# A change to a kernel

A Trainium2 kernel in Tile. Each change is traced through the code before it is run; then its result is given, and at the end why.

## The inputs

From the reference program:

~~~python
D_MODEL = 1024
BATCH = 1
SEQ = 512
DEPTH = 1
D_MIX = D_MODEL
HEAD_DIM = 64
N_Q_HEADS = 8
N_KV_HEADS = 2
Q_PER_KV = N_Q_HEADS // N_KV_HEADS
D_ATTN = N_Q_HEADS * HEAD_DIM
D_CONV = D_MIX - D_ATTN
CONV_WIDTH = 31
WINDOW = 128
BLOCK = 128
N_BUCKETS = 32
MAX_EXACT = N_BUCKETS // 2
MAX_DISTANCE = 128
D_FF = int(math.ceil(8 * D_MODEL / 3 / 256) * 256)
EPS = 1e-6
D_Q = N_Q_HEADS * HEAD_DIM
D_KV = N_KV_HEADS * HEAD_DIM
D_IN = D_Q + 2 * D_KV + 2 * D_CONV
A_GROUPS = 4
A_GROUP_DIM = 128
A_WIDTH = A_GROUPS * A_GROUP_DIM
CHUNK = 128
N_HEADS = 4
HEAD_DIM_2 = 128
B_WIDTH = N_HEADS * HEAD_DIM_2
KV_LATENT = 256
ROT_DIM = HEAD_DIM_2 // 4
IDX_HEADS = 4
IDX_DIM = 64
IDX_ROT = IDX_DIM // 4
TOPK_MAX = 256
Q_BLOCK = 128
ROPE_THETA = 500000.0
N_BRANCHES = 2
PEER_HEADS = 8
PEER_KEY_DIM = 256
PEER_HALF = PEER_KEY_DIM // 2
N_KEYS = 128
N_EXPERTS = N_KEYS * N_KEYS
PEER_TOPK = 16
PEER_BLOCK = 128
IN_WIDTH = sum(SPLITS)
_drawn_inputs = setup_inputs
def setup_inputs(seed=0):
    out = dict(first_inputs(seed))
    for name, value in second_inputs(seed + 1).items():
        if name != "x":
            out[name + "_2"] = value
    return out
def setup_inputs(seed=0):
    import zlib
    import numpy as np
    out = dict(_drawn_inputs(seed))
    spreads = {}
    factors = {'conv_ln_b': 3.159,
     'attn_sinks': 7.174,
     'norm1_g_2': 5.615,
     'v_norm_g_2': 25.198,
     'v_norm_b_2': 24.584,
     'spatial_b_2': 2.785,
     'kv_norm_g_2': 8.0,
     'q_norm_g_2': 8.0,
     'k_norm_g_2': 8.0,
     'norm2_g_2': 56.396}
    for name, (base, spread) in spreads.items():
        noise = np.random.default_rng([zlib.crc32(name.encode()), seed]).standard_normal(out[name].shape)
        drawn = base * np.exp(spread * noise) if base else spread * noise
        out[name] = __import__('jax').numpy.asarray(drawn.astype(out[name].dtype))
    for name, factor in factors.items():
        out[name] = (out[name] * factor).astype(out[name].dtype)
    return out
~~~

## The kernel

This version passes the check below. Parts that the changes do not touch are left out, as marked.

~~~python
import math
from contextlib import ExitStack
import numpy as np
import concourse.bass as bass
import concourse.tile as tile
from concourse import mybir
from concourse._compat import with_exitstack
F32 = mybir.dt.float32
F32R = mybir.dt.float32r
F16 = mybir.dt.float16
BF16 = mybir.dt.bfloat16
I32 = mybir.dt.int32
U32 = mybir.dt.uint32
AF = mybir.ActivationFunctionType
OP = mybir.AluOpType
AX = mybir.AxisListType
PSUM = bass.MemoryType.PSUM
DRAM = bass.MemoryType.DRAM
EPS = 1e-6
NEG = -1.0e30
GBUFS = 4
R_US = 2.1
TOP_US = 4.0
G1_US = 0.9
G_US = 2.4
NSPILL = 100
N_PE_TAPS = (0, 0, 0, 8)
N_GATE = 5
SA_BUFS = 4
CONV_US = 4.4
ATT_US = 2.0
ATT2_US = 1.0
TOPK_US = 3.2
ATT3_US = 4.0
N_HEAD = 3
N_RES = 2
N_U = 320
SPAIR = [N_HEAD + i for i in range(64 - N_HEAD) if i * NSPILL // 2 // (64 - N_HEAD) != (i + 1) * NSPILL // 2 // (64 - N_HEAD)]
SPILL = [2 * p + j for p in SPAIR for j in range(2)]
MAGIC = 1.5 * 2.0 ** 23
def _two_pi():
    c1 = 6.28125
    c2 = math.floor((2 * math.pi - c1) * 2.0 ** 19) / 2.0 ** 19
    return c1, c2, float(np.float32(2 * math.pi - c1 - c2))
TWO_PI = _two_pi()
PI_LO = float(np.nextafter(np.float32(math.pi), np.float32(0)))
@with_exitstack
def tile_layers(ctx: ExitStack, tc: tile.TileContext, A: dict, out: bass.AP):
    nc = tc.nc
    V, S, T, G = nc.vector, nc.scalar, nc.tensor, nc.gpsimd
    def pool(name, bufs=1, stack=ctx, **kw):
        return stack.enter_context(tc.tile_pool(name=name, bufs=bufs, **kw))
    consts = pool("consts")
    keep = pool("keep")
    ring = pool("ring")
    small = pool("small", bufs=4)
    ps = pool("ps", bufs=4, space=PSUM)
    def bank(tag):
        return ps.tile([128, 512], F32, tag=tag, name="bank_" + tag)
    h = [keep.tile([128, 1024], F32, name=f"h{tb}") for tb in range(4)]
    nc.sync.dma_start(h[0], A["x"][0, 0:128, :])
    cst = consts.tile([128, CST_W], F32)
    nc.sync.dma_start(h[1], A["x"][0, 128:256, :])
    ident = cst[:, C_ID:C_ID + 128]
    neghalf = consts.tile([128, 16], F32)
    G.memset(neghalf, -0.5)
    ones = consts.tile([128, 128], F32)
    G.memset(ones, 1.0)
    oneD = consts.tile([128, 128], F32)
    G.memset(oneD, 1.0 / 512)
    gvec = A["gvec"]
    def bcast_row(pl, src, off, n, name):
        t = pl.tile([128, n], F32, name=name)
        nc.scalar.dma_start(t, bass.AP(tensor=src.tensor, offset=src.offset + off, ap=[[0, 128], [1, n]]))
        return t
    cos = consts.tile([128, 4, 48], F32, name="cos")
    sin = consts.tile([128, 4, 48], F32, name="sin")
    def rope_tables():
        with ExitStack() as st:
            wk = pool("rope", stack=st)
            pi32 = wk.tile([128, 4], I32, name="pi32")
            nc.gpsimd.dma_start(pi32, A["positions_2"].rearrange("o (b p) -> p (o b)", p=128), allow_slow_non_contiguous=True)
            pf = wk.tile([128, 4], F32, name="pf")
            V.tensor_copy(pf, pi32)
            ang = wk.tile([128, 4, 48], F32, name="ang")
            inv = cst[:, C_INV:C_INV + 48]
            V.tensor_tensor(ang, pf[:, :, None].to_broadcast([128, 4, 48]), inv[:, None, :].to_broadcast([128, 4, 48]), op=OP.mult)
            nr = wk.tile([128, 4, 48], F32, name="nr")
# ... lines 89 to 97 left out
    pace = [None]
    lead = [None]
    normed = [None]
    turned = [None]
    def order(ins):
        return tc.issue_after(ins) if ins is not None else ExitStack()
    def unit(src, n=1024, after=(None, None)):
        raw = ring.tile([128, 1024], F32, tag="raw", name="raw", bufs=4)
        nc.sync.dma_start(raw[:, :n], src[:, :n])
        hi = ring.tile([128, 1024], F32R, tag="whi", name="whi", bufs=4)
        lo = ring.tile([128, 1024], F32R, tag="wlo", name="wlo", bufs=4)
        with order(after[0]):
            lead[0] = S.copy(hi[:, :n], raw[:, :n]).ins
        with order(after[1]):
            pace[0] = V.tensor_tensor(lo[:, :n], raw[:, :n], hi[:, :n].bitcast(F32), op=OP.subtract).ins
        return hi, lo
    wt = A["wt"]
    wpos = [0]
    def next_unit(n=1024, after=(None, None)):
        u = unit(wt[wpos[0]], n, after)
        wpos[0] += 1
        return u
    def split(hi, lo, src):
        a = S.copy(hi, src).ins
        return a, V.tensor_tensor(lo, src, hi.bitcast(F32), op=OP.subtract).ins
    def mm3(o, lh, ll, rh, rl, start, stop):
        T.matmul(o, lh, rh, start=start, stop=False)
        T.matmul(o, lh, rl, start=False, stop=False)
        T.matmul(o, ll, rh, start=False, stop=stop)
    def rsqrt(ssq, scale, shape, after=None):
        r = small.tile(shape, F32, name="rstd", tag=f"rstd{shape[1]}")
        with order(after):
            V.tensor_scalar(r, ssq, scale, EPS, op0=OP.mult, op1=OP.add)
        G.tensor_tensor(r, r, neghalf[:, :shape[1]], op=OP.pow)
        return r
    def norm(wk, src, g_b, xs=None, after=(None, None)):
        ssq = small.tile([128, 1], F32, name="ssq")
        if xs is None:
            xs = wk.tile([128, 1024], F32, name="xs", tag="xs", bufs=2)
        with order(after[0]):
            S.activation(xs, src, AF.Square, accum_out=ssq)
        r = rsqrt(ssq, 1.0 / 1024, [128, 1], after[1])
        normed[0] = V.scalar_tensor_tensor(xs, src, r, g_b, op0=OP.mult, op1=OP.mult).ins
        return xs
    def to_T(xs, hi, lo, tb):
        for hf in range(2):
            pt = bank("b")
            for k in range(4):
                T.transpose(pt[:, k * 128:(k + 1) * 128], xs[:, (hf * 4 + k) * 128:(hf * 4 + k + 1) * 128], ident)
            turned[0] = split(hi[:, tb, hf * 4:hf * 4 + 4, :], lo[:, tb, hf * 4:hf * 4 + 4, :],
                              pt.rearrange("p (k t) -> p k t", k=4))
    def proj_T(u, xhi, xlo, nk=8, c0=0, o=None):
        o = bank("a") if o is None else o
        for k in range(nk):
            mm3(o, u[0][:, c0 + k * 128:c0 + (k + 1) * 128], u[1][:, c0 + k * 128:c0 + (k + 1) * 128],
                xhi[:, :, k, :], xlo[:, :, k, :], k == 0, k == nk - 1)
        return o
    def proj_tok(os, chi, clo, tbs, ntot, start_k, us, kper, ncol):
        for j, u in enumerate(us):
            for tb in tbs:
                for kk in range(kper):
                    k = start_k + j * kper + kk
                    if k >= ntot:
                        continue
                    mm3(os[tb][:, :ncol], chi(tb, k), clo(tb, k), u[0][:, kk * ncol:(kk + 1) * ncol],
                        u[1][:, kk * ncol:(kk + 1) * ncol], k == 0, k == ntot - 1)
    def proj_first(xhi, xlo, res, after=lambda i: (None, None), n=4):
        us = []
        for hf in range(2):
            for i in range(n):
                if hf == 0:
                    us.append(next_unit(after=after(i)))
                    res.append(bank("a"))
                for k in range(8):
                    mm3(res[i][:, hf * 256:(hf + 1) * 256], us[i][0][:, k * 128:(k + 1) * 128], us[i][1][:, k * 128:(k + 1) * 128],
                        xhi[:, 2 * hf:2 * hf + 2, k, :], xlo[:, 2 * hf:2 * hf + 2, k, :], k == 0, k == 7)
            yield 0.0
    def chain(*gs):
        for g_ in gs:
            yield from g_
    def zipped(*gs):
        gs = list(gs)
        while gs:
            for g_ in list(gs):
                t = next(g_, None)
                if t is None:
                    gs.remove(g_)
                else:
                    yield t
    def advance(gen, us):
        while us > 0:
            c = next(gen, None)
            if c is None:
                return 0.0
            if c == 0.0:
                return 0.0
            us -= c
        return us
    def transition(wk, src, nk, gp, gn, xhi, xlo, first, after=None, pre=None):
        hi, lo = src
# ... lines 198 to 200 left out
        ssq = [small.tile([128, 2], F32, name=f"ssqo{tb}", bufs=2) for tb in range(4)]
        def sumsq(o, tb, hf):
            S.activation(xhi[:, tb, 4 * hf:4 * hf + 4, :], o.rearrange("p (k t) -> p k t", k=4), AF.Square,
                         accum_out=ssq[tb][:, hf:hf + 1])
# ... lines 205 to 207 left out
        for tb in range(4):
# ... lines 209 to 217 left out
        for tb in range(4):
# ... lines 219 to 221 left out
            if gp is not None:
                sumsq(os1[tb], tb, 1)
                s1 = small.tile([128, 1], F32, name="ssq1")
                V.tensor_tensor(s1, ssq[tb][:, 0:1], ssq[tb][:, 1:2], op=OP.add)
                r = rsqrt(s1, 1.0 / 1024, [128, 1])
                xs = wk.tile([128, 1024], F32, name="xs", tag="xs", bufs=2)
# ... lines 228 to 241 left out
    cathi = pc.tile([128, 4, 8, 128], F32R, name="cathi")
    catlo = pc.tile([128, 4, 8, 128], F32R, name="catlo")
    stx = ExitStack()
    px1 = pool("x1", stack=stx)
    xhi = px1.tile([128, 4, 8, 128], F32R, name="xhi")
    xlo = px1.tile([128, 4, 8, 128], F32R, name="xlo")
    with ExitStack() as st:
# ... lines 249 to 251 left out
        S.activation(small.tile([128, 1], F32, name="warm"), neghalf[:, 0:1], AF.Square)
        pr = []
        first = proj_first(xhi, xlo, pr, lambda i: turned[0] if i else (None, normed[0]), 2)
        for tb in range(4):
# ... lines 256 to 262 left out
    with ExitStack() as st:
        pa = pool("b1a", stack=st)
        wk = pool("b1wk", stack=st)
        cw = pa.tile([128, 4, 34], F32, name="cw")
# ... lines 267 to 269 left out
        acc = [pa.tile([128, 512], F32, name=f"acc{c}") for c in range(4)]
        def conv(c, a_ps, g_ps):
            sg = wk.tile([128, 512], F32, name="sg", bufs=2)
            S.activation(sg, g_ps, AF.Tanh, scale=0.5)
            hc = wk.tile([128, 542], F32, name="hc", bufs=3)
# ... lines 275 to 278 left out
            if npe:
                cp = bank("b")
                last = pace[0]
                for j in range(npe):
                    dg = wk.tile([128, 128], F32, name="dg", bufs=3)
# ... lines 284 to 287 left out
            def taps():
                if not npe:
                    S.activation(ac, hc[:, 30:542], AF.Identity, bias=cw[:, c, 31:32], scale=cw[:, c, 30:31])
                for j in range(npe, 31 if npe else 30):
                    V.scalar_tensor_tensor(ac, hc[:, j:j + 512], cw[:, c, j:j + 1], ac, op0=OP.mult, op1=OP.add)
                    yield 0.7
# ... lines 294 to 302 left out
        cst1 = pt_.tile([128, 384], F32, name="cst1")
        nc.gpsimd.dma_start(cst1, A["cst1"])
        sink = pa.tile([128, 8], F32, name="sink")
        nc.gpsimd.dma_start(sink, bass.AP(tensor=A["attn_sinks"].tensor, offset=A["attn_sinks"].offset, ap=[[0, 128], [1, 8]]))
        rb = pt_.tile([32, 8], F32, name="rb")
        nc.gpsimd.dma_start(rb, A["rel_bias"])
        oh = pt_.tile([32, 383], F32, name="oh")
# ... lines 310 to 312 left out
        bsb = pt_.tile([8, 383], F32, name="bsb")
        S.copy(bsb, bps[:8, :383])
        dpool = pool("b1d", stack=st, space=DRAM)
        bdr = dpool.tile([8, 383], F32, name="bdr")
        nc.gpsimd.dma_start(bdr, bsb)
        bias = pa.tile([128, 8, 256], F32, name="bias")
# ... lines 319 to 321 left out
        for j in range(4):
            rev = pt_.tile([128, 2, 256], F32, name="rev", bufs=2)
# ... lines 324 to 330 left out
        qT = pa.tile([128, 4, 512], F32, name="qT")
        kT = pa.tile([128, 512], F32, name="kT")
        vT = pa.tile([128, 512], F32, name="vT")
# ... lines 334 to 340 left out
        vt = pa.tile([128, 4, 128], F32, name="vt")
        S.copy(vt, vps.rearrange("p (b d) -> p b d", b=4))
        def att1(b):
            k0 = 0 if b else 128
            sas = [at.tile([128, 4, 256], F32, name="sa", bufs=SA_BUFS) for _ in range(2)]
# ... lines 346 to 357 left out
            for n in range(2):
                sa, sk = sas[n], sink[:, n * 4:n * 4 + 4]
                m = small.tile([128, 4], F32, name="m")
                V.tensor_reduce(m, sa[:, :, k0:], axis=AX.X, op=OP.max)
                V.tensor_tensor(m, m, sk, op=OP.max)
                nm = small.tile([128, 4], F32, name="nm")
                V.tensor_scalar(nm, m, -1.0, None, op0=OP.mult)
                es = small.tile([128, 4], F32, name="es")
                V.tensor_tensor(es, sk, m, op=OP.subtract)
                S.activation(es, es, AF.Exp)
                den = small.tile([128, 4], F32, name="den")
# ... lines 369 to 377 left out
                for kb in kbs:
# ... lines 379 to 381 left out
                    pT = at.tile([128, 512], F32, name="pT", bufs=2)
# ... lines 383 to 388 left out
        av = chain(zipped(att1(0), att1(1)), zipped(att1(2), att1(3)))
# ... lines 390 to 414 left out
        for c in range(4):
            V.tensor_tensor(acc[c], acc[c], mu, op=OP.subtract)
            sq = wk.tile([128, 512], F32, name="sg", bufs=2)
# ... lines 418 to 420 left out
        v4 = small.tile([128, 4], F32, name="v4")
        V.tensor_reduce(v4, var[:, 0:16].rearrange("p (c b) -> p b c", c=4), axis=AX.X, op=OP.add)
        r4 = rsqrt(v4, 1.0, [128, 4])
        S.activation(small.tile([128, 1], F32, name="warm"), r4[:, 0:1], AF.Silu)
        rdg = wk.tile([128, 4, 128], F32, name="rdg")
        for tb in range(4):
# ... lines 427 to 430 left out
        for c in range(4):
            V.tensor_tensor(acc[c], acc[c], rs, op=OP.mult)
            sl = wk.tile([128, 512], F32, name="sg", bufs=2)
# ... lines 434 to 443 left out
    xhi = px2.tile([128, 4, 8, 128], F32R, name="xhi")
    xlo = px2.tile([128, 4, 8, 128], F32R, name="xlo")
# ... lines 446 to 448 left out
        transition(wk, src1, 8, 1, 2, xhi, xlo, proj_first(xhi, xlo, pr), pre=(os0, 2))
# ... lines 450 to 452 left out
    hdhi = pc.tile([128, 22, 512], F32R, name="hdhi")
    hdlo = pc.tile([128, 22, 512], F32R, name="hdlo")
    with ExitStack() as st:
        wk = pool("ffs", stack=st)
        for f in range(22):
# ... lines 458 to 462 left out
            sg = wk.tile([128, 512], F32, name="sg", bufs=2)
# ... lines 464 to 471 left out
    xhi = px3.tile([128, 4, 8, 128], F32R, name="xhi")
    xlo = px3.tile([128, 4, 8, 128], F32R, name="xlo")
# ... lines 474 to 476 left out
    def index_proj():
        us = [next_unit(870 if j < 2 else 580) for j in range(3)]
        for tb in range(4):
            ios.append(bank("a"))
            proj_tok(ios, chi, clo, [tb], 8, 0, us, 3, 290)
            if tb == 2:
                yield
        yield
# ... lines 485 to 491 left out
    yahi = b2.tile([128, 4, 4, 128], F32R, name="yahi")
    yalo = b2.tile([128, 4, 4, 128], F32R, name="yalo")
    qT2 = b2.tile([128, 4, 512], F32, name="qT2")
    kT2 = b2.tile([128, 512], F32, name="kT2")
    vv = b2.tile([128, 4, 128], F32, name="vv")
    masks = [cst[:, C_CAUS:C_CAUS + 128]] + [b2.tile([128, (b + 1) * 128], F32, name=f"mask{b}") for b in range(1, 4)]
    gts = b2.tile([128, 2 * N_GATE, 512], F32, name="gts")
# ... lines 499 to 502 left out
    idx = [pi.tile([128, 580], F32, name=f"idx{tb}") for tb in range(4)]
    kvg = bcast_row(pi, A["gsm"], 0, 256, "kvg")
    qkg = bcast_row(pi, A["gsm"], 256, 256, "qkg")
    def rope(x, tb, off, half, nh):
        r = 2 * half
        cb = cos[:, tb, off:off + r][:, None, :].to_broadcast([128, nh, r])
        sb = sin[:, tb, off:off + r][:, None, :].to_broadcast([128, nh, r])
        tc_ = wk.tile([128, nh, r], F32, name="rc", tag="rc")
        ts_ = wk.tile([128, nh, r], F32, name="rs", tag="rs")
        V.tensor_tensor(tc_, x[:, :, 0:r], cb, op=OP.mult)
        V.tensor_tensor(ts_, x[:, :, 0:r], sb, op=OP.mult)
        V.tensor_tensor(x[:, :, 0:half], tc_[:, :, 0:half], ts_[:, :, half:r], op=OP.subtract)
        V.tensor_tensor(x[:, :, half:r], tc_[:, :, half:r], ts_[:, :, 0:half], op=OP.add)
    qiT = pi.tile([128, 2, 512], F32, name="qiT")
    kiT = pi.tile([128, 512], F32, name="kiT")
    wi = pi.tile([128, 4, 4], F32, name="wi")
    def index_block(tb):
        x5 = idx[tb][:, 256:576].rearrange("p (n d) -> p n d", n=5)
        rope(x5, tb, 32, 8, 5)
        kk = wk.tile([128, 2, 64], F32, name="kk")
# ... lines 523 to 533 left out
        for h2 in range(2):
# ... lines 535 to 538 left out
            for hh in range(2):
                rl = wk.tile([128, 512], F32, name="rl", bufs=2)
# ... lines 541 to 548 left out
    for tb in range(4):
        S.copy(idx[tb][:, 0:290], ios[tb][:, :290])
    us = [next_unit(870 if j < 2 else 580) for j in range(3)]
    for tb in range(4):
# ... lines 553 to 556 left out
    def topk(b):
        sc = masks[b]
        for r_ in range(16):
            m8 = small.tile([128, 8], F32, name="m8")
            V.max(out=m8, in_=sc)
            V.match_replace(out=sc, in_to_replace=m8, in_values=sc, imm_value=-3.3e38)
            yield 2 * (60 + 128 * (b + 1)) / 960
        V.tensor_scalar(sc, sc, -3.2e38, NEG, op0=OP.is_gt, op1=OP.mult)
        yield 0.4
    def att2s():
        for b in range(4):
            yield from att2(b)
    tk = chain(topk(1), topk(2), topk(3), att2s())
    d = 0.0
    cnhi = pi.tile([128, 4, 2, 128], F32R, name="cnhi")
    cnlo = pi.tile([128, 4, 2, 128], F32R, name="cnlo")
    ukv = next_unit(512)
    for tb in range(4):
        ckv = idx[tb][:, 0:256]
        cn = wk.tile([128, 256], F32, name="cn")
        s1 = small.tile([128, 1], F32, name="ssq1")
        S.activation(cn, ckv, AF.Square, accum_out=s1)
        r = rsqrt(s1, 1.0 / 256, [128, 1])
        V.scalar_tensor_tensor(cn, ckv, r, kvg, op0=OP.mult, op1=OP.mult)
# ... lines 581 to 589 left out
    for tb in range(4):
# ... lines 591 to 595 left out
        qk = wk.tile([128, 5, 128], F32, name="qk", bufs=2)
        s5 = small.tile([128, 5], F32, name="s5")
# ... lines 598 to 606 left out
        S.activation(uTs[tb], proj_T(next_unit(), xhi, xlo, o=bank("b")), AF.Gelu_apprx_tanh)
# ... lines 608 to 619 left out
    ybhi = pat.tile([128, 4, 4, 128], F32R, name="ybhi")
    yblo = pat.tile([128, 4, 4, 128], F32R, name="yblo")
    sta = ExitStack()
    wa = pool("b2aw", stack=sta, side="right")
    def att2(b):
        n = (b + 1) * 128
        sa = wa.tile([128, 4, 512], F32, name="sa", bufs=1)
# ... lines 627 to 631 left out
        nm = small.tile([128, 4], F32, name="nm4")
        V.tensor_reduce(nm, sa[:, :, :n], axis=AX.X, op=OP.max)
        V.tensor_scalar(nm, nm, -1.0, None, op0=OP.mult)
        den = small.tile([128, 4], F32, name="den4")
# ... lines 636 to 643 left out
        for kb in range(b + 1):
# ... lines 645 to 647 left out
            pT = wa.tile([128, 512], F32, name="pT", bufs=2)
# ... lines 649 to 656 left out
    wsT = wk.tile([128, 4, 128], F32, name="wsT")
# ... lines 658 to 661 left out
    bs = wk.tile([1, 512], F32, name="bs")
# ... lines 663 to 668 left out
    for tb in range(4):
        gv = wk.tile([128, 512], F32, name=f"gv{tb}")
        S.activation(gv, vbk[tb], AF.Gelu_apprx_tanh)
        bst = small.tile([128, 6], F32, name="bst")
        V.bn_stats(bst, gv)
        mv = small.tile([128, 2], F32, name="mv")
# ... lines 675 to 677 left out
        V.tensor_tensor(gv, gv, vg, op=OP.mult)
        V.tensor_tensor(gv, gv, vb, op=OP.add)
        vn.append(gv)
    def gate(dst):
        S.activation(dst, proj_T(next_unit(), xhi, xlo), AF.Tanh, scale=0.5)
# ... lines 683 to 689 left out
        for tb in range(4):
# ... lines 691 to 693 left out
        V.tensor_tensor(uT, uT, zb, op=OP.mult)
# ... lines 695 to 706 left out
    with ExitStack() as st:
        wk = pool("b2m", stack=st)
        mgr = [wk.tile([128, 512], F32, name=f"mg{m}") for m in range(8)]
        for m in range(8):
            if m < N_GATE:
                t1, t2 = gts[:, 2 * m, :], gts[:, 2 * m + 1, :]
            else:
                t1, t2 = [wk.tile([128, 512], F32, name=f"gx{j}", bufs=2) for j in range(2)]
# ... lines 715 to 730 left out
    xhi8 = px.tile([128, 8, 512], F32R, name="xhi")
    xlo8 = px.tile([128, 8, 512], F32R, name="xlo")
    xhi = xhi8.rearrange("p k (b t) -> p b k t", b=4)
    xlo = xlo8.rearrange("p k (b t) -> p b k t", b=4)
    hn3 = h[0]
    hn2 = h[1]
    gidx2 = px.tile([128, 64], I32, name="gidx2")
    ga2 = px.tile([128, 64], F32, name="ga2")
    gidx = px.tile([128, 128], I32, name="gidx")
    ggate = px.tile([128, 128], F32, name="ggate")
    ga = px.tile([128, 128], F32, name="ga")
    pg = pool("pg", side="right")
    gres = []
    drp = pool("peerd", space=DRAM)
    h_dram = drp.tile([3, 128, 1024], F32, name="h_dram")
    g_dram = drp.tile([16 - N_RES, 128, 24, 8, 16], F32, name="g_dram")
    a_dram = drp.tile([32, 128, 4, N_U], F32, name="a_dram")
    def xs4(tb):
        if tb < 3:
            nc.scalar.dma_start(h_dram[tb], h[tb])
        return (None, None, hn2, hn3)[tb]
    pr4 = []
    with ExitStack() as st:
        wk = pool("tr3", stack=st)
        transition(wk, (lambda tb, k: mghi[:, tb, k, :], lambda tb, k: mglo[:, tb, k, :]), 8, None, 5, xhi, xlo,
                   proj_first(xhi, xlo, pr4), xs4)
    stx.close()
    nc.scalar.dma_start(hn2[0:64], hn2[64:128])
    def u_block(i1, ap, tag):
        u = unit(A["ut"][i1])
        o = bank(tag)[:, :N_U]
        for k in range(8):
            mm3(o, u[0][:, k * 128:(k + 1) * 128], u[1][:, k * 128:(k + 1) * 128],
                xhi8[:, k, 0:N_U], xlo8[:, k, 0:N_U], k == 0, k == 7)
        S.activation(ap, o, AF.Gelu_apprx_tanh)
    def gather(table, idx, k):
        r = pg.tile([128, 1024], F32, name="rows", bufs=GBUFS)
        G.indirect_dma_start(out=r, out_offset=None, in_=table,
                             in_offset=bass.IndirectOffsetOnAxis(ap=idx[:, k:k + 1], axis=0))
        return r
    def gathered():
        for k in range(64):
            r = gather(A["peer_u"], gidx2, k)
            with tc.issue_after(pace[0]):
                V.scalar_tensor_tensor(r, r, 1.0, hn2, op0=OP.mult, op1=OP.mult, accum_out=ga2[:, k:k + 1])
            yield 1.2
        made2.append(True)
        while len(ready) < 2:
            yield 0.0
        for k in range(128):
            r = gather(A["peer_u"], gidx, k)
            with tc.issue_after(pace[0]):
                V.scalar_tensor_tensor(r, r, 1.0, hn3, op0=OP.mult, op1=OP.mult, accum_out=ga[:, k:k + 1])
            yield 1.2
        S.activation(ga, ga, AF.Gelu_apprx_tanh)
        V.tensor_tensor(ga, ga, ggate, op=OP.mult)
        for k in range(128):
            r = gather(A["peer_v"], gidx, k)
            with tc.issue_after(pace[0]):
                V.scalar_tensor_tensor(h[3], r, ga[:, k:k + 1], h[3], op0=OP.mult, op1=OP.add)
            yield 1.2
    def top_keys(sub, tb, hps):
        sv, si = tops[tb]
        for hp in hps:
            x = sub[:, hp, :]
            with order(pace[0]):
                V.max(out=sv[:, hp, 0:8], in_=x)
                V.max_index(out=si[:, hp, 0:8], in_max=sv[:, hp, 0:8], in_values=x)
                V.match_replace(out=x, in_to_replace=sv[:, hp, 0:8], in_values=x, imm_value=-3.0e38)
                V.max(out=sv[:, hp, 8:16], in_=x)
                V.max_index(out=si[:, hp, 8:16], in_max=sv[:, hp, 8:16], in_values=x)
            yield 1.0
    def keys(pr, tb):
        sv, si = tops[tb]
        sf = pr.tile([128, 8, 2, 16], F16, name="sf")
        V.tensor_copy(sf, si.rearrange("p (h a) k -> p h a k", a=2))
        s4 = sv.rearrange("p (h a) k -> p h a k", a=2)
        bv = pr.tile([128, 8, 16], F32, name="bv")
        bp = pr.tile([128, 8, 16], U32, name="bp")
# ... lines 810 to 815 left out
        for j in range(8):
# ... lines 817 to 824 left out
            yield 1.1
        ki_ = pr.tile([128, 2, 128], U32, name="ki_")
        kf = pr.tile([128, 2, 128], F16, name="kf")
        bpf = bp.rearrange("p h k -> p (h k)")
        sl = pr.tile([128, 2, 128], F32, name="slot")
# ... lines 830 to 840 left out
        for a in range(2):
            for b0 in range(0, 16, 8):
                sx = pr.tile([128, 4, 128, 2], F16, name="ohh", bufs=2).rearrange("p x i t -> p (x i t)")
                S.copy(sx.rearrange("p (b h k) -> p b h k", b=8, h=8),
                       sf[:, :, a, b0:b0 + 8].rearrange("p h b -> p b h")[:, :, :, None].to_broadcast([128, 8, 8, 16]))
                eq = pr.tile([128, 4, 128, 2], F16, name="ohl", bufs=2).rearrange("p x i t -> p (x i t)")
# ... lines 847 to 854 left out
                yield 1.2
        if tb == 2:
            S.copy(sl, pt2[:, 0:256].rearrange("p (a s) -> p a s", a=2))
            for p0 in (0, 64):
                s0 = 64 - p0
# ... lines 860 to 862 left out
        ge = pr.tile([128, 8, 16], F32, name="ge")
        V.tensor_tensor(ge, bv, bv[:, :, 0:1].to_broadcast([128, 8, 16]), op=OP.subtract)
        S.activation(ge, ge, AF.Exp)
        gsu = small.tile([128, 8], F32, name="gsu")
        V.tensor_reduce(gsu, ge, axis=AX.X, op=OP.add)
# ... lines 868 to 883 left out
        if tb == 2:
            S.activation(gT2, pt[:, 320:384], AF.Copy, scale=2.0 ** -14)
        yield 2.0
    def weights2():
        S.activation(zg[64:128, 0:64], ga2[64:128], AF.Gelu_apprx_tanh)
        S.activation(zg[0:64, 64:128], ga2[0:64], AF.Gelu_apprx_tanh)
        zp = bank("b")[:, 0:64]
        T.matmul(zp, zg, fold, start=True, stop=True)
        V.tensor_tensor(gT2, zp, gT2, op=OP.mult)
        for j in range(3):
            V.tensor_copy(w2s[:, j], gT2)
            if j < 2:
                V.tensor_tensor(gT2, gT2, w2s[:, j], op=OP.subtract)
    def build(pr, tb):
        sT = sTs[tb]
        for ts in range(8):
            gt = pr.tile([128, 128, 16], F32, name="gt", bufs=2)
            for t8 in range(0, 16, 8):
                made = tb == 2 and ts >= 4
                part = lambda x, t: x[:, t:t + 8].rearrange("p (g q) -> p g q", g=4)[:, :, None, :].to_broadcast([128, 4, 128, 2])
                t0 = ts * 16 + t8
                oh1 = pr.tile([128, 4, 128, 2], F16, name="oh1", bufs=2)
                oh2 = pr.tile([128, 4, 128, 2], F16, name="oh2", bufs=1)
                io = iota16[:, None].to_broadcast([128, 4, 128, 2])
                V.tensor_tensor(oh1, io, part(sT[:, 0], t0), op=OP.is_equal)
                V.tensor_tensor(oh2, io, part(sT[:, 1], t0), op=OP.is_equal)
                ohs = []
                for name in ("ohh", "ohl", "ohm")[:3 if made else 2]:
                    o_ = pr.tile([128, 4, 128, 2], F16, name=name, bufs=1 if name == "ohm" else 2)
                    o_ = o_.bitcast(BF16) if made else o_[:]
                    x_ = part(w2s[:, len(ohs)], t0 - 64) if made else part(sT[:, 2 + len(ohs)], t0)
                    V.tensor_tensor(o_, oh2, x_, op=OP.mult)
                    ohs.append(o_)
                for q in range(2):
                    gp = bank("b").rearrange("p (t i) -> p t i", t=4)
                    for j in range(4):
                        g2, t2 = 2 * q + j // 2, j % 2
                        for o_ in ohs:
                            T.matmul(gp[:, j, :], o_[:, g2, :, t2], oh1[:, g2, :, t2], start=o_ is ohs[0], stop=o_ is ohs[-1])
                    S.activation(gt[:, :, t8 + 4 * q:t8 + 4 * q + 4].rearrange("p i t -> p t i"), gp, AF.Copy,
                                 scale=1.0 if made else 2.0 ** -14)
                yield 2.4
            for g in range(N_RES):
                S.copy(gres[g][:, tb * 8 + ts], gt[:, 8 * g:8 * g + 8, :])
            nc.scalar.dma_start(g_dram[:, :, tb * 8 + ts].rearrange("g p i t -> p g (i t)"),
                                gt[:, 8 * N_RES:, :].rearrange("p (g i) t -> p g (i t)", i=8))
    gat = gathered()
    ready, made2 = [], []
    with ExitStack() as st:
        ptop = pool("ptop", stack=st)
        sTs = {tb: ptop.tile([128, 4, 128], F16, name=f"sT{tb}") for tb in (0, 2)}
        sTs[1] = sTs[0]
        gT2 = ptop.tile([128, 64], F32, name="gT2")
        w2s = ptop.tile([128, 3, 64], BF16, name="w2s")
        zg = ptop.tile([128, 128], F32, name="zg")
        G.memset(zg, 0.0)
        fold = ptop.tile([128, 64], F32, name="fold")
        V.tensor_tensor(fold, ident[:, 0:64], ident[:, 64:128], op=OP.add)
        turn16 = ptop.tile([128, 128], F16, name="turn16")
        V.tensor_copy(turn16.rearrange("p (a t) -> p a t", a=2), ident[:, None, 64:128].to_broadcast([128, 2, 64]))
        tops = [(ptop.tile([128, 16, 16], F32, name=f"sv{tb}"), ptop.tile([128, 16, 16], U32, name=f"si{tb}")) for tb in range(4)]
        iota16 = ptop.tile([128, 128, 2], F16, name="iota16")
        V.tensor_copy(iota16, cst[:, C_IOTA:C_IOTA + 128][:, :, None].to_broadcast([128, 128, 2]))
        iotab = ptop.tile([128, 16, 128], F16, name="iotab")
        V.tensor_copy(iotab, cst[:, C_IOTA:C_IOTA + 16][:, :, None].to_broadcast([128, 16, 128]))
        ident16 = ptop.tile([128, 128], F16, name="ident16")
        V.tensor_copy(ident16, ident)
        st2 = ExitStack()
        pk = pool("pk", stack=st2)
        sub = [pk.tile([128, 16, 128], F32, name=f"sub{tb}") for tb in range(4)]
        skT = pk.tile([128, 16, 128], F32, name="skT")
        nc.scalar.dma_start(skT, A["skT"])
        todo = []
        def routed():
            while todo or not keyed:
                if todo:
                    yield from todo.pop(0)
                else:
                    yield 0.0
            st2.close()
            pres = pool("pres", side="right")
            gres.extend(pres.tile([128, 24, 8, 16], F32, name=f"gres{g}") for g in range(N_RES))
            pr = pool("pr", stack=st)
            yield from keys(pr, 2)
            yield from keys(pr, 3)
            for tb in (0, 1):
                yield from keys(pr, tb)
                yield from build(pr, tb)
            while not made2:
                next(gat)
            weights2()
# ... lines 975 to 977 left out
        route = routed()
        d1 = d2 = 0.0
        for c4 in range(4):
            sb_ = [bank("b") for _ in range(4)]
            for j in range(4):
                hp = c4 * 4 + j
                qc = pk.tile([128, 512], F32, name="qc", bufs=2)
                S.copy(qc, pr4[j] if c4 == 0 else proj_T(next_unit(), xhi, xlo))
                for tb in range(4):
                    T.matmul(sb_[tb][:, j * 128:(j + 1) * 128], qc[:, tb * 128:(tb + 1) * 128], skT[:, hp, :],
                             start=True, stop=True)
                if c4:
                    d1 = advance(route, d1 + TOP_US)
            for tb in range(4):
                S.copy(sub[tb][:, c4 * 4:c4 * 4 + 4, :], sb_[tb].rearrange("p (a n) -> p a n", a=4))
            todo += [top_keys(sub[tb], tb, range(c4 * 4, c4 * 4 + 4)) for tb in (2, 3, 0, 1)]
        keyed.append(True)
        for n4 in range(0, len(SPILL), 4):
            ab = ptop.tile([128, 4, N_U], F32, name="ab", bufs=2)
            for j in range(4):
                u_block(SPILL[n4 + j], ab[:, j, :], "a")
                d1 = advance(route, d1 + R_US)
                if ready:
                    d2 = advance(gat, d2 + G1_US)
            nc.scalar.dma_start(a_dram[n4 // 4], ab)
        for _ in route:
            pass
    with ExitStack() as st:
        pv = pool("pv", stack=st)
        yb_ = [[bank("a") for _ in range(2)] for _ in range(2)] + [[bank("b") for _ in range(2)]]
        state = {"debt": 0.0}
        def first(p, j):
            if j == 0:
                if p in SPAIR:
                    n = SPAIR.index(p)
                    if n % 2 == 0:
                        state["al"] = pv.tile([128, 4, N_U], F32, name="al", bufs=2)
                        nc.sync.dma_start(state["al"], a_dram[n // 2])
                    state[p] = state["al"][:, 2 * (n % 2):2 * (n % 2) + 2, :]
                else:
                    state[p] = pv.tile([128, 2, N_U], F32, name="av", bufs=2)
            if p not in SPAIR:
                u_block(2 * p + j, state[p][:, j, :], "b")
        def second(p):
            i1 = 2 * p
            if i1 % 8 == 0 and i1 // 8 < N_RES:
                state["gl"] = gres[i1 // 8]
            elif i1 % 8 == 0:
                state["gl"] = pv.tile([128, 24, 8, 16], F32, name="gl", bufs=2)
                nc.sync.dma_start(state["gl"], g_dram[i1 // 8 - N_RES])
            av = state.pop(p)
            g4 = state["gl"][:, :, i1 % 8:i1 % 8 + 2, :]
            V.tensor_tensor(g4[:, 0:N_U // 16], av.rearrange("p b (s t) -> p s b t", t=16), g4[:, 0:N_U // 16], op=OP.mult)
            whi = pv.tile([128, 2, 384], F32R, name="wvhi", bufs=3)
            wlo = pv.tile([128, 2, 384], F32R, name="wvlo", bufs=3)
            split(whi.rearrange("p b (s t) -> p s b t", t=16), wlo.rearrange("p b (s t) -> p s b t", t=16), g4)
            return whi, wlo
        def v_block(i1, w):
            vu = unit(A["peer_v"][i1 * 128:(i1 + 1) * 128, :])
            for tb in range(3):
                for hf in range(2):
                    mm3(yb_[tb][hf], w[0][:, i1 % 2, tb * 128:(tb + 1) * 128], w[1][:, i1 % 2, tb * 128:(tb + 1) * 128],
                        vu[0][:, hf * 512:(hf + 1) * 512], vu[1][:, hf * 512:(hf + 1) * 512], i1 == 0, i1 == 127)
        for j in range(2):
            first(0, j)
        w = second(0)
        first(1, 0)
        for p in range(64):
            if p < 63:
                first(p + 1, 1)
                wn = second(p + 1)
            v_block(2 * p, w)
            state["debt"] = advance(gat, state["debt"] + G_US)
            if p < 62:
                first(p + 2, 0)
            v_block(2 * p + 1, w)
            state["debt"] = advance(gat, state["debt"] + G_US)
            w = wn
        for _ in gat:
            pass
        nc.sync.dma_start(out[0, 384:512, :], h[3])
        for tb in range(3):
            nc.sync.dma_start(h[tb], h_dram[tb])
        for tb in range(3):
# ... lines 1062 to 1065 left out
C_ID, C_CAUS, C_INV, C_IOTA = 0, 128, 256, 304
CST_W = 432
def _bucket(d):
    if d < 16:
        return d
    big = 16 + int(np.float32(np.log(np.float32(d) / np.float32(16))) / np.float32(math.log(8.0)) * np.float32(16))
    return min(big, 31)
# ... lines 1073 to 1088 left out
def _chunk(m, cols):
    w = m[:, cols]
    k = w.shape[0] // 128
    w = w.reshape(k, 128, -1).transpose(1, 0, 2).reshape(128, -1)
    u = np.zeros((128, 1024), np.float32)
    u[:, :w.shape[1]] = w
    return u
def _pack(I):
    I = {k: np.asarray(v) for k, v in I.items()}
    A, U = {}, []
# ... lines 1099 to 1101 left out
    def ag(c):
        U.append(_chunk(w, ar(768 + c * 128, 896 + c * 128)))
        U.append(_chunk(w, ar(1280 + c * 128, 1408 + c * 128)))
# ... lines 1105 to 1118 left out
    def tok(w, ncol, kper):
        for n in range(w.shape[1] // ncol):
            for k in range(0, w.shape[0] // 128, kper):
                U.append(_chunk(w[k * 128:(k + kper) * 128], ar(n * ncol, (n + 1) * ncol)))
# ... lines 1123 to 1135 left out
    def gate(m):
        for j in range(2):
            U.append(_chunk(w, 2116 + j * 1024 + ar(m * 128, m * 128 + 128)))
# ... lines 1139 to 1165 left out
def kernel(**inputs):
    import concourse.bacc as _bacc
    from concourse.bass_utils import run_bass_kernel_spmd as _run
    arrays = _pack(inputs)
    nc = _bacc.Bacc("TRN2", target_bir_lowering=False, num_devices=1)
    aps = {n: nc.dram_tensor(f"in_{n}_dram", a.shape, mybir.dt.from_np(a.dtype), kind="ExternalInput").ap()
           for n, a in arrays.items()}
    out = nc.dram_tensor("out_0_dram", (1, 512, 1024), F32, kind="ExternalOutput").ap()
    with tile.TileContext(nc) as tc:
        tile_layers(tc, aps, out)
    r = _run(nc, [{f"in_{n}_dram": a for n, a in arrays.items()}], core_ids=[0])
    return r.results[0]["out_0_dram"]
~~~

## The check

Each version is built for the chip and then run in the instruction-level simulator with its race detector on. The run must end, and the outputs must be finite and agree with the reference within bounds. A version can fail by a data race, a semaphore race, a deadlock, NaN or inf, wrong values, a read of memory that it has not written, or a refusal by the build. The simulator fills memory that was never written with NaN and refuses most reads of bytes that still belong to an earlier tile. Tile gives a tile its slot at its first write; tiles of one tag take their slots in the order in which the code first writes them, while other ready work may be reordered; a deadlock over slots is found when the kernel is built.

## Change 1, to the kernel above

~~~diff
--- before.py
+++ after.py
@@ -19,11 +19,11 @@
 EPS = 1e-6
 NEG = -1.0e30
 GBUFS = 4
-R_US = 2.1
-TOP_US = 4.0
-G1_US = 0.9
-G_US = 2.4
-NSPILL = 100
+TOP_US = 5.0
+R_US = 4.6
+G_US = 5.4
+GATHER = 1.0
+NSPILL = 112
 N_PE_TAPS = (0, 0, 0, 8)
 N_GATE = 5
 SA_BUFS = 4
@@ -33,10 +33,10 @@
 TOPK_US = 3.2
 ATT3_US = 4.0
 N_HEAD = 3
-N_RES = 2
+N_RES = 3
+DMA_SCRATCH = 4096
 N_U = 320
 SPAIR = [N_HEAD + i for i in range(64 - N_HEAD) if i * NSPILL // 2 // (64 - N_HEAD) != (i + 1) * NSPILL // 2 // (64 - N_HEAD)]
-SPILL = [2 * p + j for p in SPAIR for j in range(2)]
 MAGIC = 1.5 * 2.0 ** 23
 def _two_pi():
     c1 = 6.28125
@@ -52,8 +52,9 @@
         return stack.enter_context(tc.tile_pool(name=name, bufs=bufs, **kw))
     consts = pool("consts")
     keep = pool("keep")
-    ring = pool("ring")
     small = pool("small", bufs=4)
+    str_ = ExitStack()
+    ring = pool("ring", stack=str_)
     ps = pool("ps", bufs=4, space=PSUM)
     def bank(tag):
         return ps.tile([128, 512], F32, tag=tag, name="bank_" + tag)
@@ -740,7 +741,8 @@
     ggate = px.tile([128, 128], F32, name="ggate")
     ga = px.tile([128, 128], F32, name="ga")
     pg = pool("pg", side="right")
-    gres = []
+    pres = pool("pres", side="right")
+    gres = [pres.tile([128, 24, 8, 16], F32, name=f"gres{g}") for g in range(N_RES)]
     drp = pool("peerd", space=DRAM)
     h_dram = drp.tile([3, 128, 1024], F32, name="h_dram")
     g_dram = drp.tile([16 - N_RES, 128, 24, 8, 16], F32, name="g_dram")
@@ -756,13 +758,24 @@
                    proj_first(xhi, xlo, pr4), xs4)
     stx.close()
     nc.scalar.dma_start(hn2[0:64], hn2[64:128])
-    def u_block(i1, ap, tag):
-        u = unit(A["ut"][i1])
-        o = bank(tag)[:, :N_U]
-        for k in range(8):
-            mm3(o, u[0][:, k * 128:(k + 1) * 128], u[1][:, k * 128:(k + 1) * 128],
-                xhi8[:, k, 0:N_U], xlo8[:, k, 0:N_U], k == 0, k == 7)
-        S.activation(ap, o, AF.Gelu_apprx_tanh)
+    str_.close()
+    ring2 = pool("ring2")
+    def pair_unit(src):
+        raw = ring2.tile([128, 2, 1024], F32, tag="raw", name="raw", bufs=2)
+        nc.sync.dma_start(raw, src)
+        hi = ring2.tile([128, 2, 1024], F32R, tag="whi", name="whi", bufs=2)
+        lo = ring2.tile([128, 2, 1024], F32R, tag="wlo", name="wlo", bufs=2)
+        lead[0] = S.copy(hi, raw).ins
+        pace[0] = V.tensor_tensor(lo, raw, hi.bitcast(F32), op=OP.subtract).ins
+        return hi, lo
+    def u_pair(p, ap, tag):
+        u = pair_unit(A["ut"][2 * p:2 * p + 2].rearrange("b p c -> p b c"))
+        for j in range(2):
+            o = bank(tag)[:, :N_U]
+            for k in range(8):
+                mm3(o, u[0][:, j, k * 128:(k + 1) * 128], u[1][:, j, k * 128:(k + 1) * 128],
+                    xhi8[:, k, 0:N_U], xlo8[:, k, 0:N_U], k == 0, k == 7)
+            S.activation(ap[:, j, :], o, AF.Gelu_apprx_tanh)
     def gather(table, idx, k):
         r = pg.tile([128, 1024], F32, name="rows", bufs=GBUFS)
         G.indirect_dma_start(out=r, out_offset=None, in_=table,
@@ -773,7 +786,7 @@
             r = gather(A["peer_u"], gidx2, k)
             with tc.issue_after(pace[0]):
                 V.scalar_tensor_tensor(r, r, 1.0, hn2, op0=OP.mult, op1=OP.mult, accum_out=ga2[:, k:k + 1])
-            yield 1.2
+            yield 1.3
         made2.append(True)
         while len(ready) < 2:
             yield 0.0
@@ -781,14 +794,14 @@
             r = gather(A["peer_u"], gidx, k)
             with tc.issue_after(pace[0]):
                 V.scalar_tensor_tensor(r, r, 1.0, hn3, op0=OP.mult, op1=OP.mult, accum_out=ga[:, k:k + 1])
-            yield 1.2
+            yield 1.3
         S.activation(ga, ga, AF.Gelu_apprx_tanh)
         V.tensor_tensor(ga, ga, ggate, op=OP.mult)
         for k in range(128):
             r = gather(A["peer_v"], gidx, k)
             with tc.issue_after(pace[0]):
                 V.scalar_tensor_tensor(h[3], r, ga[:, k:k + 1], h[3], op0=OP.mult, op1=OP.add)
-            yield 1.2
+            yield 1.3
     def top_keys(sub, tb, hps):
         sv, si = tops[tb]
         for hp in hps:
@@ -799,7 +812,7 @@
                 V.match_replace(out=x, in_to_replace=sv[:, hp, 0:8], in_values=x, imm_value=-3.0e38)
                 V.max(out=sv[:, hp, 8:16], in_=x)
                 V.max_index(out=si[:, hp, 8:16], in_max=sv[:, hp, 8:16], in_values=x)
-            yield 1.0
+            yield 1.6
     def keys(pr, tb):
         sv, si = tops[tb]
         sf = pr.tile([128, 8, 2, 16], F16, name="sf")
@@ -822,7 +835,7 @@
             o8 = bv[:, j, 8:16]
             V.max(out=o8, in_=x)
             V.max_index(out=bp[:, j, 8:16], in_max=o8, in_values=x)
-            yield 1.1
+            yield 1.4
         ki_ = pr.tile([128, 2, 128], U32, name="ki_")
         kf = pr.tile([128, 2, 128], F16, name="kf")
         bpf = bp.rearrange("p h k -> p (h k)")
@@ -852,7 +865,7 @@
                     T.matmul(pt[:, a * 128:(a + 1) * 128], l, r, start=(b0 + b == 0), stop=(b0 + b == 15))
                     if tb == 2:
                         T.matmul(pt2[:, a * 128:(a + 1) * 128], turn16, e3[:, b], start=(b0 + b == 0), stop=(b0 + b == 15))
-                yield 1.2
+                yield 1.4
         if tb == 2:
             S.copy(sl, pt2[:, 0:256].rearrange("p (a s) -> p a s", a=2))
             for p0 in (0, 64):
@@ -883,7 +896,7 @@
         S.copy(sTs[tb], pt.rearrange("p (a t) -> p a t", a=4))
         if tb == 2:
             S.activation(gT2, pt[:, 320:384], AF.Copy, scale=2.0 ** -14)
-        yield 2.0
+        yield 3.0
     def weights2():
         S.activation(zg[64:128, 0:64], ga2[64:128], AF.Gelu_apprx_tanh)
         S.activation(zg[0:64, 64:128], ga2[0:64], AF.Gelu_apprx_tanh)
@@ -915,14 +928,14 @@
                     V.tensor_tensor(o_, oh2, x_, op=OP.mult)
                     ohs.append(o_)
                 for q in range(2):
-                    gp = bank("b").rearrange("p (t i) -> p t i", t=4)
+                    gp = bank("b").rearrange("p (i t) -> p i t", t=4)
                     for j in range(4):
                         g2, t2 = 2 * q + j // 2, j % 2
                         for o_ in ohs:
-                            T.matmul(gp[:, j, :], o_[:, g2, :, t2], oh1[:, g2, :, t2], start=o_ is ohs[0], stop=o_ is ohs[-1])
-                    S.activation(gt[:, :, t8 + 4 * q:t8 + 4 * q + 4].rearrange("p i t -> p t i"), gp, AF.Copy,
+                            T.matmul(gp[:, :, j], o_[:, g2, :, t2], oh1[:, g2, :, t2], start=o_ is ohs[0], stop=o_ is ohs[-1])
+                    S.activation(gt[:, :, t8 + 4 * q:t8 + 4 * q + 4], gp, AF.Copy,
                                  scale=1.0 if made else 2.0 ** -14)
-                yield 2.4
+                yield 3.4 if made else 2.7
             for g in range(N_RES):
                 S.copy(gres[g][:, tb * 8 + ts], gt[:, 8 * g:8 * g + 8, :])
             nc.scalar.dma_start(g_dram[:, :, tb * 8 + ts].rearrange("g p i t -> p g (i t)"),
@@ -950,7 +963,8 @@
         V.tensor_copy(ident16, ident)
         st2 = ExitStack()
         pk = pool("pk", stack=st2)
-        sub = [pk.tile([128, 16, 128], F32, name=f"sub{tb}") for tb in range(4)]
+        sub = [gres[tb].rearrange("p s i t -> p (s i t)")[:, 0:2048].rearrange("p (a n) -> p a n", a=16) if tb < 2 else
+               pk.tile([128, 16, 128], F32, name=f"sub{tb}") for tb in range(4)]
         skT = pk.tile([128, 16, 128], F32, name="skT")
         nc.scalar.dma_start(skT, A["skT"])
         todo = []
@@ -961,12 +975,11 @@
                 else:
                     yield 0.0
             st2.close()
-            pres = pool("pres", side="right")
-            gres.extend(pres.tile([128, 24, 8, 16], F32, name=f"gres{g}") for g in range(N_RES))
             pr = pool("pr", stack=st)
             yield from keys(pr, 2)
             yield from keys(pr, 3)
             for tb in (0, 1):
+                yield from top_keys(sub[tb], tb, range(16))
                 yield from keys(pr, tb)
                 yield from build(pr, tb)
             while not made2:
@@ -982,7 +995,10 @@
             for j in range(4):
                 hp = c4 * 4 + j
                 qc = pk.tile([128, 512], F32, name="qc", bufs=2)
-                S.copy(qc, pr4[j] if c4 == 0 else proj_T(next_unit(), xhi, xlo))
+                if c4 and j % 2 == 0:
+                    uq = pair_unit(wt[wpos[0]:wpos[0] + 2].rearrange("b p c -> p b c"))
+                    wpos[0] += 2
+                S.copy(qc, pr4[j] if c4 == 0 else proj_T((uq[0][:, j % 2], uq[1][:, j % 2]), xhi, xlo))
                 for tb in range(4):
                     T.matmul(sb_[tb][:, j * 128:(j + 1) * 128], qc[:, tb * 128:(tb + 1) * 128], skT[:, hp, :],
                              start=True, stop=True)
@@ -990,34 +1006,33 @@
                     d1 = advance(route, d1 + TOP_US)
             for tb in range(4):
                 S.copy(sub[tb][:, c4 * 4:c4 * 4 + 4, :], sb_[tb].rearrange("p (a n) -> p a n", a=4))
-            todo += [top_keys(sub[tb], tb, range(c4 * 4, c4 * 4 + 4)) for tb in (2, 3, 0, 1)]
+            todo += [top_keys(sub[tb], tb, range(c4 * 4, c4 * 4 + 4)) for tb in (2, 3)]
         keyed.append(True)
-        for n4 in range(0, len(SPILL), 4):
+        for n2 in range(0, len(SPAIR), 2):
             ab = ptop.tile([128, 4, N_U], F32, name="ab", bufs=2)
-            for j in range(4):
-                u_block(SPILL[n4 + j], ab[:, j, :], "a")
-                d1 = advance(route, d1 + R_US)
+            for j in range(2):
+                u_pair(SPAIR[n2 + j], ab[:, 2 * j:2 * j + 2, :], "a")
                 if ready:
-                    d2 = advance(gat, d2 + G1_US)
-            nc.scalar.dma_start(a_dram[n4 // 4], ab)
+                    g1 = GATHER * (2 - len(made2))
+                    d2 = advance(gat, d2 + g1)
+                d1 = advance(route, d1 + R_US - (g1 if ready else 0.0))
+            nc.scalar.dma_start(a_dram[n2 // 2], ab)
         for _ in route:
             pass
     with ExitStack() as st:
         pv = pool("pv", stack=st)
         yb_ = [[bank("a") for _ in range(2)] for _ in range(2)] + [[bank("b") for _ in range(2)]]
         state = {"debt": 0.0}
-        def first(p, j):
-            if j == 0:
-                if p in SPAIR:
-                    n = SPAIR.index(p)
-                    if n % 2 == 0:
-                        state["al"] = pv.tile([128, 4, N_U], F32, name="al", bufs=2)
-                        nc.sync.dma_start(state["al"], a_dram[n // 2])
-                    state[p] = state["al"][:, 2 * (n % 2):2 * (n % 2) + 2, :]
-                else:
-                    state[p] = pv.tile([128, 2, N_U], F32, name="av", bufs=2)
-            if p not in SPAIR:
-                u_block(2 * p + j, state[p][:, j, :], "b")
+        def first(p):
+            if p in SPAIR:
+                n = SPAIR.index(p)
+                if n % 2 == 0:
+                    state["al"] = pv.tile([128, 4, N_U], F32, name="al", bufs=2)
+                    nc.sync.dma_start(state["al"], a_dram[n // 2])
+                state[p] = state["al"][:, 2 * (n % 2):2 * (n % 2) + 2, :]
+            else:
+                state[p] = pv.tile([128, 2, N_U], F32, name="av", bufs=2)
+                u_pair(p, state[p], "b")
         def second(p):
             i1 = 2 * p
             if i1 % 8 == 0 and i1 // 8 < N_RES:
@@ -1032,26 +1047,22 @@
             wlo = pv.tile([128, 2, 384], F32R, name="wvlo", bufs=3)
             split(whi.rearrange("p b (s t) -> p s b t", t=16), wlo.rearrange("p b (s t) -> p s b t", t=16), g4)
             return whi, wlo
-        def v_block(i1, w):
-            vu = unit(A["peer_v"][i1 * 128:(i1 + 1) * 128, :])
-            for tb in range(3):
-                for hf in range(2):
-                    mm3(yb_[tb][hf], w[0][:, i1 % 2, tb * 128:(tb + 1) * 128], w[1][:, i1 % 2, tb * 128:(tb + 1) * 128],
-                        vu[0][:, hf * 512:(hf + 1) * 512], vu[1][:, hf * 512:(hf + 1) * 512], i1 == 0, i1 == 127)
-        for j in range(2):
-            first(0, j)
+        def v_pair(p, w):
+            vu = pair_unit(A["peer_v"][p * 256:(p + 1) * 256, :].rearrange("(b p) c -> p b c", b=2))
+            for j in range(2):
+                for tb in range(3):
+                    for hf in range(2):
+                        mm3(yb_[tb][hf], w[0][:, j, tb * 128:(tb + 1) * 128], w[1][:, j, tb * 128:(tb + 1) * 128],
+                            vu[0][:, j, hf * 512:(hf + 1) * 512], vu[1][:, j, hf * 512:(hf + 1) * 512],
+                            p == 0 and j == 0, p == 63 and j == 1)
+        first(0)
         w = second(0)
-        first(1, 0)
         for p in range(64):
             if p < 63:
-                first(p + 1, 1)
+                first(p + 1)
                 wn = second(p + 1)
-            v_block(2 * p, w)
-            state["debt"] = advance(gat, state["debt"] + G_US)
-            if p < 62:
-                first(p + 2, 0)
-            v_block(2 * p + 1, w)
-            state["debt"] = advance(gat, state["debt"] + G_US)
+            v_pair(p, w)
+            state["debt"] = advance(gat, state["debt"] + G_US + (0.0 if p in SPAIR else G_US / 2))
             w = wn
         for _ in gat:
             pass
@@ -1167,7 +1178,7 @@
     import concourse.bacc as _bacc
     from concourse.bass_utils import run_bass_kernel_spmd as _run
     arrays = _pack(inputs)
-    nc = _bacc.Bacc("TRN2", target_bir_lowering=False, num_devices=1)
+    nc = _bacc.Bacc("TRN2", target_bir_lowering=False, num_devices=1, dynamic_dma_scratch_size=DMA_SCRATCH)
     aps = {n: nc.dram_tensor(f"in_{n}_dram", a.shape, mybir.dt.from_np(a.dtype), kind="ExternalInput").ap()
            for n, a in arrays.items()}
     out = nc.dram_tensor("out_0_dram", (1, 512, 1024), F32, kind="ExternalOutput").ap()
~~~

### Trace

1. Hunks in order.
- Constants: `TOP_US`, `R_US`, `G_US` change; `GATHER` and `DMA_SCRATCH = 4096` are new; `NSPILL` 112, `N_RES` 3; `SPILL` goes.
- `ring` moves after `small`, into `str_`.
- `pres` opens beside `pg`; the three `gres` tiles are created before the transition.
- `u_block` goes. `str_.close()`, `ring2`, `pair_unit` (tags raw, whi, wlo, 2 slots each) and `u_pair` come.
- Yield costs change in `gathered`, `top_keys`, `keys`, `build`.
- `build`: PSUM bank `gp` becomes `(i t)`, matmul output `gp[:, :, j]`, plain evacuation.
- `sub[0]`, `sub[1]` become views of `gres[0]`, `gres[1]`.
- `routed`: the `pres` creation goes; `top_keys` for tb 0 and 1 comes inside the last loop; `todo` keeps tb 2 and 3.
- Query projection takes pairs of units; the spill loop runs over pairs.
- `first`, `second`, `v_pair` work per pair.
- `Bacc` gets a 4096-byte scratch.

2. Constants. Does the new spill count fit its loops? `NSPILL // 2` is 56, spread over 61 pair positions, so `SPAIR` has 56 entries. `range(0, 56, 2)` gives 28 trips, n2 = 0 to 54, and `a_dram[n2 // 2]` reaches 27 of 32. Reading uses `n // 2` for n 0 to 55, again at most 27. `g_dram` has 16 − 3 = 13 rows; `gt[:, 8 * N_RES:, :]` is 128 − 24 = 104 rows of i, that is 13 groups of 8. `second` reads `i1 // 8 - N_RES`, 0 to 12. Counts agree.

3. Ring. Old `ring`: 3 tags × 4 slots × 4 KiB = 48 KiB. `ring2`: 3 tags × 2 slots × 8 KiB = 48 KiB. No printed call of `unit` or `next_unit` follows `str_.close()`; the remaining loads use `pair_unit`. Some pools open and close on left-out lines, so whether the space of `ring` is the top of its side cannot be seen. No total can be formed for the earlier `gres` tiles (36 KiB) either.

4. `pair_unit` shapes. `A["ut"][2*p:2*p+2].rearrange("b p c -> p b c")` is [128, 2, 1024], equal to `raw`; the SBUF side steps partitions only in dim 0. For `peer_v`, rows p·256 + b·128 + partition match the old `i1 * 128` with i1 = 2p + b. The query units are read for j = 0, 2 with `wpos` rising by 2, and j = 1, 3 use index 1 of the held pair. In `v_pair` start falls on p 0, j 0 and stop on p 63, j 1, one open group per bank. Correct.

5. PSUM in `build`. Does a stride-4 output break the groups? For each j the inner loop runs all of `ohs` from start to stop before j + 1 starts. The Trainium skill's PSUM page says a starting matmul clears the bank's bits but not its data, and a strided output sets bits only on the columns it addresses. So j = 1 clears bits that column set 0 no longer needs, and four sets fill 512 floats. The copy then reads [128, 128, 4] into `gt[:, :, t8+4q : t8+4q+4]`, the same (i, t) mapping as before. It closes.

6. Bank counts in the last phase. `yb_` holds four "a" banks and two "b" banks; `u_pair(p, ..., "b")` takes two more "b", each evacuated by `S.activation` before reuse. Four of each tag exist, so nothing waits on a bank that is never released.

7. `first` and `second`. Start: `first(0)`, `second(0)`; then p = 0 does `first(1)`, `second(1)`, `v_pair(0)`. `SPAIR` begins at 3 or later, so the `av` tiles come first. p = 62 does `first(63)`; p = 63 does only `v_pair(63)`. Three weight slots serve at most two live pairs. `al` loaded at even n is still `state["al"]` at the next odd n.

8. Spill loop names. `g1` is assigned only under `if ready`, and `(g1 if ready else 0.0)` is evaluated before `advance(route, ...)` can change `ready`. Between the two tests stands only `advance(gat, ...)`, and printed `gathered` appends to `made2`, not to `ready`. No unbound name.

9. The alias. `gres[tb].rearrange("p s i t -> p (s i t)")[:, 0:2048]` covers 2048 / (8 × 16) = 16 of the 24 s slots, and `a=16` makes sub's row hp exactly slot s = hp. The query loop fills all 16 rows of `sub[0]` and `sub[1]`: c4 = 0 writes rows 0 to 3, c4 = 3 writes rows 12 to 15. The writer before first read is therefore `S.copy(sub[tb][:, c4 * 4:c4 * 4 + 4, :], ...)`. No unwritten read here.

10. Who reads those rows, and when? `todo` now holds only `for tb in (2, 3)`. The sole readers of `sub[0]` and `sub[1]` are in `yield from top_keys(sub[tb], tb, range(16))` in the loop `for tb in (0, 1)`. Trip tb = 0: `top_keys(sub[0])` fills `tops[0]`, `keys(pr, 0)`, then `build(pr, 0)`. Does `build(pr, 0)` stay within slots already consumed?

11. `build` ends each ts with `for g in range(N_RES): S.copy(gres[g][:, tb * 8 + ts], gt[:, 8 * g:8 * g + 8, :])`. With tb = 0, ts = 0: slot 0 of `gres[0]`, `gres[1]`, `gres[2]`. ts = 4: slot 4 of each. ts = 7: slot 7 of each. `gres[0]` slots were consumed by `top_keys(sub[0])`. `gres[1]` slots 0 to 7 are `sub[1][:, 0:8, :]`, which nothing has read yet.

12. Trip tb = 1: `top_keys(sub[1], 1, range(16))` starts with `x = sub[:, 0, :]`, which is `gres[1][:, 0]`, now the gates of block 0's tokens 0 to 15 for first keys 8 to 15. The same holds for hp 1 to 7; hp 8 to 15 still hold scores. The copies precede the reads in code order on the same tile, so Tile orders them as read-after-write: no race, and every byte belongs to the live tile, so no refused read.

13. Is the damage finite and visible? The gate rows are finite and mostly zero, so `V.max` and `V.max_index` select keys unrelated to the query in the rows of heads 0 to 3 (`p (h a) k`, a = 2, hp 0 to 7). `keys(pr, 1)` turns them into expert choices and exponentials of differences from the maximum, all finite on the printed lines. Tokens 128 to 255 then draw wrong experts in four of eight heads, and `v_pair` accumulates them into the `yb_[1]` banks.

14. Remaining places. `DMA_SCRATCH` shrinks the descriptor carveout; the gathers move 128 rows each, and the Trainium skill does not say that 4096 bytes is too little for that. `while not made2: next(gat)` ends, since `made2` is set before the wait on `ready`.

15. Weighing: space and pool order cannot be totalled and stay a possible build refusal. The overwrite of `sub[1]` rows 0 to 7 by `build(pr, 0)` is certain on every schedule. The forecast is a completed run with finite but wrong outputs for the second token block.

Verdict before the run: it gives wrong values (chance of passing: 4 in 100).

### Result

The version produced NaN or inf.

~~~text
NonfiniteError: gres1_6486 has 3923 nonfinite elements, 3.9906819661458335%
~~~

## Trying a fix

Steps 11 and 12 found the clobbered `gres[1]` slots 0 to 7. Late `match_replace` also leaves -3.0e38 among those gates; multiplying by `av` overflows. `gres1`'s 3923 nonfinite elements are 3.99% of 98304, exactly `g4`'s 128 × 24 × 2 × 16, read by `split`.

~~~diff
--- before.py
+++ after.py
@@ -981,4 +981,5 @@
             for tb in (0, 1):
                 yield from top_keys(sub[tb], tb, range(16))
+            for tb in (0, 1):
                 yield from keys(pr, tb)
                 yield from build(pr, tb)
~~~

Both score views are consumed into separate `tops` tiles before any `build` writes `gres`, so block 1 gets true keys, and `build` overwrites every -3.0e38 in slots 0 to 15. No tile or byte is added, and the build already fitted. The order of `gat` against `route` shifts slightly; `made2` and `ready` still end their waits. A wrong value hidden behind the first error remains possible, but the printed mappings agree. Chance of passing: 90 in 100.

The patched version passed the check.

The passing run confirms that finishing both searches before the first `build` removes the fault; the patched version was not run on a chip. It cures the fault and keeps the aliases and the rest of the change. It gives up only the place of block 1's search after `build(pr, 0)`: that `build` now comes behind it. The lines that append to `ready` are left out; that its wait still ends is borne out by the passing run, not by the printed code.

## Why change 1 failed

The rule is in the code: `top_keys` writes its operand, through `V.match_replace(out=x, ...)`, so a score view that shares bytes with results must be searched before the results are stored. `build(pr, 1)` writes only slots 8 to 15, so nothing cleared the stamps in block 0's slots. Before the change the scores had `pk` tiles of their own. A chip executes the same ordered writes, so its gates would be ruined too (not run).

The trace in hindsight. Steps 9 to 12 found the overlapping slots and the wrong order, but step 12 treated `top_keys` as a reader only. Step 10 asked whether `build(pr, 0)` hurt `sub[1]`; the opposite question, whether `top_keys(sub[1], ...)` hurt the gates, was never asked, though the write stands in full in the code.

Step 13, "Is the damage finite and visible?", followed only the wrong expert choices for tokens 128 to 255. It missed that tokens 0 to 127 lose gates for first keys 8 to 15, and that `second` multiplies those gates by activations. With fp32's limit near 3.4e38, an activation above about 1.134 is enough, which makes the result inf instead of finite wrong values. Step 15's forecast of finite outputs, wrong only in the second token block, is false for the same reason.

The misread search for block 1 in steps 12 and 13 is real as well, and the order of the patched version removes it.

To carry over. When scratch is aliased onto a result buffer, list every in-place write of the scratch's consumers as well as their reads, and check that none touches a shared byte after a result is stored there. Carry any sentinel left behind into the next arithmetic before calling the damage finite.
